# A change to a kernel

A Trainium2 kernel in raw Bass. Each change is traced through the code before it is run; then its result is given, and at the end why.

## The inputs

From the reference program:

~~~python
D_MODEL = 1024
BATCH = 1
SEQ = 512
DEPTH = 1
HEAD_DIM = 64
ROPE_THETA = 10000.0
RMS_EPS = 1e-6
NEG_INF = -1e30
Q_BLOCK = 64
A_HEADS = 8
IDX_HEADS = 8
IDX_DIM = 32
DSA_TOPK_MAX = 256
B_HEADS = 8
B_KV_HEADS = 2
B_GROUP = B_HEADS // B_KV_HEADS
CMP_LEN = 32
CMP_STRIDE = 16
CMP_HIDDEN = 128
SLC_LEN = 64
SLC_TOPN = 16
WINDOW = 512
N_GROUPS = 4
EXPERTS_PER_GROUP = 8
N_EXPERTS = N_GROUPS * EXPERTS_PER_GROUP
TOP_K_INNER = 2
D_EXPERT = 256
MOE_BLOCK = 256
IN_SPLITS = (A_HEADS * HEAD_DIM, HEAD_DIM, HEAD_DIM, IDX_HEADS * IDX_DIM, IDX_DIM, IDX_HEADS,
             B_HEADS * HEAD_DIM, 6 * B_KV_HEADS * HEAD_DIM, 3 * B_HEADS, D_MODEL, D_MODEL)
IN_WIDTH = sum(IN_SPLITS)
SPLIT_POINTS = tuple(int(v) for v in np.cumsum(IN_SPLITS)[:-1])
DEPTH_2 = 2
MIX_WIDTH = D_MODEL
ATT_WIDTH = MIX_WIDTH // 2
FOURIER_WIDTH = MIX_WIDTH - ATT_WIDTH
N_HEADS = 8
HEAD_DIM_2 = ATT_WIDTH // (2 * N_HEADS)
V_HEAD_DIM = 2 * HEAD_DIM_2
N_FGROUPS = 4
Q_BLOCK_2 = 128
def setup_inputs(seed=0):
    out = dict(first_inputs(seed))
    for name, value in second_inputs(seed + 1).items():
        if name != "x":
            out[name + "_2"] = value
    return out
def setup_inputs(seed=0):
    import zlib
    import numpy as np
    out = dict(_drawn_inputs(seed))
    spreads = {}
    factors = {'pe_k': 8.0,
     'b_group': 8.0,
     'b_expert': 8.0,
     'norm_final': 2.699,
     'ln_in_g_2': 5.126,
     'ln_in_b_2': 3.022,
     'subln_g_2': 38.45,
     'b_f_2': 34.529,
     'ln1_g_2': 3.953,
     'ln1_b_2': 3.587,
     'ln2_g_2': 3.871,
     'ln2_b_2': 10.131}
    for name, (base, spread) in spreads.items():
        noise = np.random.default_rng([zlib.crc32(name.encode()), seed]).standard_normal(out[name].shape)
        drawn = base * np.exp(spread * noise) if base else spread * noise
        out[name] = jnp.asarray(drawn.astype(out[name].dtype))
    for name, factor in factors.items():
        out[name] = (out[name] * factor).astype(out[name].dtype)
    return out
~~~

## The kernel

This version passes the check below. Parts that the changes do not touch are left out, as marked.

~~~python
from contextlib import ExitStack
import math
import numpy as np
import concourse.bass as bass
from concourse import mybir
F32 = mybir.dt.float32
F32R = mybir.dt.float32r
I32 = mybir.dt.int32
U32 = mybir.dt.uint32
ALU = mybir.AluOpType
ACT = mybir.ActivationFunctionType
AX = mybir.AxisListType.X
P = 128
S = 512
D = 1024
NT = S // P
# ... lines 17 to 35 left out
        self.pos = 0
# ... lines 37 to 58 left out
    def __init__(self, e, sem, n=0):
        self.e, self.sem, self.n = e, sem, n
    def wait(self, back=0):
        if self.n > back:
            self.e.wait_ge(self.sem, self.n - back)
    def inc(self, inst):
        inst.then_inc(self.sem, 1)
        self.n += 1
# ... lines 67 to 69 left out
    chunks, at, twins = [], {}, {}
    def add(name, w, kt, ks, cols, cw, rows="(k p) n -> p k n"):
# ... lines 72 to 112 left out
        loads.append((i, cells, max((held[c] for c in cells if c in held), default=None)))
# ... lines 114 to 119 left out
def halves_places(n, apart, whole):
    place, before, last, r = [], [], {}, 0
    for i in range(n):
# ... lines 123 to 128 left out
        place.append(s)
        before.append(last.get(s))
        last[s] = i
    return place, before
def build_program(nc, io):
    with ExitStack() as ctx:
        sems = {}
        goes_on = {
            "ya0": ("x0", 16), "ya1": ("x1", 16), "ya2": ("x2", 16), "ya3": ("x3", 16),
            "ya4": ("gs0", 80), "ya5": ("gs1", 80), "h22": ("gs0", 64), "h23": ("gs1", 64), "ya6": ("gs2", 64), "ya7": ("gs3", 64), "h20": ("gl0", 64), "h21": ("gl1", 64),
            "g2": ("g1", 16), "wf": ("g1", 32), "gF": ("pos", 16), "bf": ("pos", 32), "gL": ("pe", 32), "gO": ("pe", 64),
            "wr": ("w1k", 16), "sg": ("w1k", 48), "br": ("w1v", 16), "c1": ("w1v", 48), "x": ("invf", 16), "gD": ("invf", 32),
# ... lines 141 to 147 left out
            "n_s": ("cp_dup", 4), "n_h": ("cp_w2", 4), "n_l": ("cp_w1", 2), "spl_h": ("gns", 1), "spl": ("rt_sin", 2), "w_mm": ("pj_a", 10),
            "w_h": ("pj_v", 10), "w_l": ("gt_sig", 16), "uc_h": ("mc", 2), "uc_l": ("n1_xn", 4), "uf_h": ("cp2", 2), "uf_l": ("ptc", 2),
            "fold": ("cm", 4),
            "ff_s": ("tk", 99), "ff_u": ("rq_v", 0), "ff_h": ("cv", 10), "ff_l": ("ve0", 0),
        }
        products = [("pj", 15), ("gt", 8), ("mg", 8), ("wout", 6)]
# ... lines 154 to 160 left out
        def sem(name):
            name = goes_on.get(name, (name,))[0]
            if name not in sems:
                sems[name] = ctx.enter_context(nc.semaphore("s_" + name))
            return sems[name]
        def at(name, n=0):
            return sem(name), goes_on.get(name, (name, 0))[1] + n
        M = Memory(nc)
        ti = M.place(I32, 96)
        bank = [ctx.enter_context(nc.psum_tensor(f"b{i}", [P, 512], F32)) for i in range(8)]
# ... lines 171 to 173 left out
        chunks, CH, twins = weight_chunks(io)
# ... lines 175 to 195 left out
        PJ = M.f(4, 2240)
        RT = M.f(12, 128)
        RTr = [RT[:, i, :].rearrange("p (t d) -> p t d", t=4) for i in range(12)]
        SN, CS, NSN, NCS = RTr[4], RTr[5], RTr[6], RTr[7]
# ... lines 200 to 203 left out
        invf = M.f(32)
        posf = M.f(4)
        M8 = M.f(3, 8)
        GNS = M.f(4, 24)
        M.line()
        AT0 = M.pos
        TM = M.f(4, 1024)
        TM1 = M.pos
# ... lines 212 to 219 stand in the diff
        KQ = M.pos
        kI = M.r(512)
        qI = [M.r(512) for _ in range(2)]
        hI = [M.r(512) for _ in range(2)]
        RL = [TM[:, 2, 0:512], TM[:, 3, 0:512], TM[:, 2, 512:1024], TM[:, 3, 512:1024]]
# ... lines 225 to 240 left out
        M.pos = KQ
        KS = [M.f(512) for _ in range(3)]
        QS = [M.f(512) for _ in range(2)]
        M.pos = HT1
        QS.append(M.f(512))
        sm = M.f(3, 8)
        M.pos = TM1
# ... lines 248 to 252 left out
        M.pos = OAB
        OA = (M.r(4, 512), M.r(4, 512))
        OB = (M.r(4, 512), M.r(4, 512))
        M.pos = FX
# ... lines 257 to 262 left out
        M.pos = X1E
# ... lines 264 to 267 left out
        M.pos = X1E
        XTO = [(M.r(8, 128), M.r(8, 128)) for _ in range(2)]
        ATO = (M.r(2, 128), M.r(2, 128))
        M.pos = XN0
# ... lines 272 to 276 left out
        M.pos = HT0
# ... lines 278 to 283 left out
        M.pos = HT0 + 3072
# ... lines 285 to 310 left out
        M.pos = OW0
# ... lines 312 to 314 left out
        M.pos = ring0
# ... lines 316 to 318 left out
        M.pos = M.size - 3072
        gF, gL, bL = M.f(1024), M.f(1024), M.f(1024)
        M.pos = X1E
# ... lines 322 to 336 left out
        M.pos = LAY
# ... lines 338 to 355 left out
        M.pos = PT0
        c1, wf = M.f(256), M.f(512)
        M.pos = EE0 + 2048
        C1s, wfR = (M.r(256), M.r(256)), (M.r(512), M.r(512))
        M.pos = EE0
        gO, bO = M.f(1024), M.f(1024)
        M.pos = LAY
# ... lines 363 to 366 left out
        M.pos = UU0
        gD, bD = M.f(1024), M.f(1024)
        assert M.pos <= M.size
        M.pos = XS
        whi.append(M.r(1024))
        wlo.append(M.r(1024))
        EV = DUP
        Hs = X1
        def meet(e):
            met[e] = met.get(e, 0) + 4
            e.drain().then_inc(sem("meet"), 1)
            e.wait_ge(sem("meet"), met[e])
# ... lines 379 to 383 left out
        def load_chunks(e, first, end):
            for i, cells, before in LOADS:
                if not first <= i < end:
                    continue
                if before in WHOLE:
                    e.wait_ge(*at("w_used", before + 1))
                elif before is not None:
                    e.wait_ge(*at("w_lo", halved_by(before)))
                elif RING <= cells[0] < GAINS:
                    e.wait_ge(*at("w_used", CH["up0"]))
                elif GATED <= cells[0] < RING:
                    e.wait_ge(*at("mg_v", 40))
                elif cells[0] >= TAIL:
                    e.wait_ge(*at("w_used", CH["wout"]))
# ... lines 398 to 403 left out
        halved = {"hi": 0, "lo": 0}
        def hi_to(e, n):
            while halved["hi"] < n:
                i = halved["hi"]
                halved["hi"] += 1
                if i in WHOLE:
                    continue
                cell, of, n_landed = RX[i]
                e.wait_ge(*at(f"w_raw{of}", n_landed))
                if HB[i] is not None:
                    e.wait_ge(*at("w_used", HB[i] + 1))
                e.activation(flat(whi[HX[i]], i), flat(raw[cell], i), ACT.Copy).then_inc(sem("w_hi"), 1)
        def lo_to(e, n):
            while halved["lo"] < n:
                i = halved["lo"]
                halved["lo"] += 1
                if i in WHOLE:
                    continue
                e.wait_ge(*at("w_hi", halved_by(i)))
                e.tensor_tensor(flat(wlo[HX[i]], i), flat(raw[RX[i][0]], i), fr(flat(whi[HX[i]], i)), ALU.subtract).then_inc(sem("w_lo"), 1)
        def chunk(e, i):
            e.wait_ge(*at("w_lo", halved_by(i)))
            return view(whi[HX[i]], i), view(wlo[HX[i]], i)
# ... lines 427 to 430 left out
        def mm3(e, out, xh, xl, yh, yl, start, stop):
            e.matmul(out, xh, yh, start=start, stop=False, skip_group_check=True)
            e.matmul(out, xh, yl, start=False, stop=False, skip_group_check=True)
            return e.matmul(out, xl, yh, start=False, stop=stop, skip_group_check=True)
        def gemm_tail(e, name, units, xhi, xlo, banks, behind):
            w = [chunk(e, i) for i, _ in units]
            for t in range(NT):
                sl = slice(t * P, t * P + P)
                for n, (i, ks) in enumerate(units):
                    hi, lo = w[n]
                    for kk, k in enumerate(ks):
                        end = n == len(units) - 1 and kk == len(ks) - 1
                        m = mm3(e, bank[banks[t]][:, :], xhi[:, k, sl], xlo[:, k, sl], hi[:, kk, :], lo[:, kk, :], False, end)
                    if t == 3:
                        m.then_inc(sem("w_used"), 1)
# ... lines 446 to 455 stand in the diff
                        k = 2 * s + kk
                        for t in range(NT):
                            if k == 0:
                                free(e, j, t)
                            sl = slice(t * P, t * P + P)
                            m = mm3(e, bank[banks[j][t]][:, 0:width], xhi[:, k, sl], xlo[:, k, sl], hi[:, kk, :], lo[:, kk, :], k == 0, k == kt - 1)
                            if k == kt - 1 and t < 3:
                                m.then_inc(sem("mm_" + name), 1)
                    m.then_inc(sem("w_used"), 1)
                    if after:
                        after(e, j * (kt // 2) + s)
                if last:
                    ss = range(kt // 2 - last, kt // 2)
                    gemm_tail(e, name, [(c0 + j * (kt // 2) + s, (2 * s, 2 * s + 1)) for s in ss], xhi, xlo, banks[j], behind)
        def tok_done(e, name, c0, kt, j, t):
            if t < 3:
                e.wait_ge(*at("mm_" + name, 3 * j + t + 1))
            else:
                e.wait_ge(*at("w_used", c0 + (j + 1) * (kt // 2)))
        def gemm_feat(e, name, c0, xhi, xlo, kt, bs, free, after=None):
            for s in range(kt // 4):
                hi, lo = chunk(e, c0 + s)
                for kk in range(4):
                    k = 4 * s + kk
                    for f in range(2):
                        if k == 0:
                            free(e, f)
                        sl = slice(f * P, f * P + P)
                        m = mm3(e, bank[bs[f]][:, :], hi[:, kk, sl], lo[:, kk, sl], xhi[:, k, :], xlo[:, k, :], k == 0, k == kt - 1)
                        if k == kt - 1 and f == 0:
                            m.then_inc(sem("mm_" + name), 1)
                m.then_inc(sem("w_used"), 1)
                if after:
                    after(e, s)
        def feat_halves(e, name, c0, xhi, xlo, bs, u, amid):
            w = [chunk(e, c0), chunk(e, c0 + 1)]
            for half in range(2):
                c = slice(256 * half, 256 * half + 256)
                e.wait_ge(*at("tr_lo", 8 * u + 4 * half + 4))
                for f, k in [(f, k) for f in range(2) for k in range(8)] if half == 0 else [(f, k) for k in range(8) for f in range(2)]:
                    hi, lo = w[k // 4]
                    sl = slice(f * P, f * P + P)
                    m = mm3(e, bank[bs[f]][:, c], hi[:, k % 4, sl], lo[:, k % 4, sl], xhi[:, k, c], xlo[:, k, c], k == 0, k == 7)
# ... lines 499 to 502 left out
            m.then_inc(sem("w_used"), 2)
        def turn_pe(e, u, t, src, banks):
            for g in range(2):
                b = banks[2 * (t % 2) + g]
                if t > 1:
                    e.wait_ge(*(at("tr_lo", 8 * u + 2 * (t - 2) + g + 1) if u < 2 else at("tr_v", 8 * (u - 2) + 2 * (t - 2) + g + 1)))
                for k in range(4):
                    m = e.transpose(bank[b][:, k * P:k * P + P], src[:, (4 * g + k) * P:(4 * g + k + 1) * P], ident)
                m.then_inc(sem("tr_pe"), 1)
        def turn_act(e, u, t, hi, banks):
            for g in range(2):
                pv = bank[banks[2 * (t % 2) + g]][:, :].rearrange("p (k n) -> p k n", k=4)
                e.wait_ge(*at("tr_pe", 8 * u + 2 * t + g + 1))
                e.activation(hi[:, 4 * g:4 * g + 4, t * P:t * P + P], pv, ACT.Copy).then_inc(sem("tr_hi"), 1)
        def turn_dve(e, u, t, hi, lo, banks):
            for g in range(2):
                pv = bank[banks[2 * (t % 2) + g]][:, :].rearrange("p (k n) -> p k n", k=4)
                h, l = hi[:, 4 * g:4 * g + 4, t * P:t * P + P], lo[:, 4 * g:4 * g + 4, t * P:t * P + P]
                e.wait_ge(*at("tr_hi", 8 * u + 2 * t + g + 1))
                e.tensor_tensor(l, pv, fr(h), ALU.subtract).then_inc(sem("tr_lo"), 1)
        def gained_act(e, n, t, hi, banks):
            for g in range(2):
                e.wait_ge(*at("tr_pe", 8 * (n + 2) + 2 * t + g + 1))
                if g == 0:
                    e.wait_ge(*at("tr_lo", 8 * (n + 2) + 2 * t))
                for k in range(4):
                    m = e.activation(EV[g][:, k * P:k * P + P], bank[banks[2 * (t % 2) + g]][:, k * P:k * P + P], ACT.Identity,
# ... lines 530 to 536 left out
        def gained_lo(e, n, t, hi, lo):
            for g in (1, 0):
                h, l = hi[:, 4 * g:4 * g + 4, t * P:t * P + P], lo[:, 4 * g:4 * g + 4, t * P:t * P + P]
                e.wait_ge(*(at("tr_h1", 4 * n + t + 1) if g else at("tr_hi", 16 + 4 * n + t + 1)))
                e.tensor_tensor(l, EV[g].rearrange("p (k n) -> p k n", k=4), fr(h), ALU.subtract).then_inc(sem("tr_lo"), 1)
        def settle(e, n, t, g, b):
            e.wait_ge(*at("tr_pe", 8 * (n + 2) + 2 * t + 2))
# ... lines 544 to 547 left out
        def rms_square(e, u, t, x, st, scr):
            if u + t > 0:
                e.wait_ge(*at("rms_sq", SQUARES[u] + t))
            e.activation(scr, x[:, t, :], ACT.Square, accum_out=st[:, 8 + t:9 + t]).then_inc(sem("rms_sq"), 1)
# ... lines 552 to 589 left out
        def vector_layer_norm(e, n, before, hi, lo, chunk_to):
            for t in range(NT):
# ... lines 592 to 596 left out
                if t > 0:
                    gained_lo(e, n, t - 1, hi, lo)
                if t == 2:
                    lo_to(e, chunk_to)
            gained_hi(e, n, 3, hi)
            gained_lo(e, n, 3, hi, lo)
        def scalar_layer_norm(e, n, hi, banks, chunk_to):
            for t in range(NT):
                if t > 0:
                    gained_act(e, n, t - 1, hi, banks)
                if t == 2:
                    hi_to(e, chunk_to)
                ln_apply(e, n, t)
            gained_act(e, n, 3, hi, banks)
        def turns(e, n, banks):
            def one(t):
                e.wait_ge(*at("ln_ap", 4 * n + t + 1))
                turn_pe(e, n + 2, t, Hs[:, t, :], banks)
# ... lines 615 to 630 left out
            for p0, p1, col in ((64, 128, 0), (32, 64, 1), (64, 96, 2)):
                c.wait()
                c.inc(e.memset(mneg[p0:p1, col:col + 1], -1.0))
            c.wait()
            c.inc(e.memset(eps[:, 0:1], -0.5))
# ... lines 636 to 682 stand in the diff
        C2 = float(np.frombuffer(np.uint32(np.frombuffer(np.float32(C2).tobytes(), np.uint32)[0] & 0xFFFFF000).tobytes(), np.float32)[0])
        C3 = float(np.float32(2 * math.pi - 6.28125 - C2))
        def proj_out(e, j, t):
            dst, src = PJ[:, t, 448 * j:448 * j + 448], bank[PJB[j][t]][:, 0:448]
            tok_done(e, "pj", CH["proj"], 8, j, t)
            if t % 2:
                e.tensor_copy(dst, src).then_inc(sem("pj_v"), 1)
            else:
                e.activation(dst, src, ACT.Copy).then_inc(sem("pj_a"), 1)
# ... lines 692 to 707 left out
        def ix_cols(h):
            return PJ[:, :, KI:KI + 32] if h < 0 else PJ[:, :, QI + 32 * h:QI + 32 * h + 32]
# ... lines 710 to 719 left out
        def tensor_index(e, i):
# ... lines 721 to 729 left out
            for h in ix_pairs(i - 2):
# ... lines 731 to 735 left out
                for t in range(NT):
# ... lines 737 to 752 left out
        def vector_index(e, i):
            if i == -1:
                proj_landed(e, 3)
                e.wait_ge(*at("rt", 22))
                c = Chain(e, *at("ix_rope"))
                rope(e, c, PJ[:, :, KI:KI + 32], 1, 16, CS[:, :, 0:32:2], SN[:, :, 0:32:2], TM)
                rope(e, c, PJ[:, :, QI:QI + 256], 8, 16, CS[:, :, 0:32:2], SN[:, :, 0:32:2], TM)
            for h in ix_pairs(i - 4):
                for qt in (1, 2, 3) if h >= 0 else ():
                    n = 3 * h + qt - 1
                    w = (qt + 1) * P
                    wcol = PJ[:, qt, WI + h:WI + h + 1]
# ... lines 765 to 783 left out
        WA = [AC[:, q, 0:(q + 2) * P] for q in range(3)]
        WB = [TM[:, q, 0:(q + 2) * P] for q in range(3)]
        def vector_topk(e, r):
            src, dst = (WA, WB) if r % 2 == 0 else (WB, WA)
# ... lines 788 to 796 left out
            for q in range(3) if r < 16 else ():
                e.wait_ge(*at("tk", 6 * r + q + 1))
                e.match_replace(dst[q], M8[:, q, :], src[q], -3e38).then_inc(sem("tk"), 1)
        def gpsimd_compress(e, s):
            for kvh in range(2):
                q, col = 2 * s + kvh, KVB + 128 * s + 64 * kvh
                e.wait_ge(*(at("ix_tr", 9) if s == 0 else at("cp_tr", q - 1)))
                doubled(e, q % 2, PJ[:, :, col:col + 64], 64, 2).then_inc(sem("cp_dup"), 1)
# ... lines 805 to 871 left out
        def tensor_queries(e, pr):
# ... lines 873 to 876 left out
            for t in range(NT):
                m = e.transpose(bank[pr % 2][:, t * P:t * P + P], PJ[:, t, QB + P * pr:QB + P * pr + P], ident)
# ... lines 879 to 884 left out
        def tensor_block_scores(e, pr):
            e.wait_ge(*at("cq_n", pr + 1))
            e.wait_ge(*at("cp_k", 4))
            for t in range(NT):
# ... lines 889 to 892 left out
        def tensor_block_turn(e):
            e.wait_ge(*at("cv", 10))
            e.wait_ge(*at("cq_n", 4))
            for kvh in range(2):
                for t in range(NT):
# ... lines 898 to 917 left out
        def vector_block_scores(e):
# ... lines 919 to 922 left out
            for t in range(NT):
# ... lines 924 to 947 left out
        def tensor_proj(e):
            def free(e, j, t):
                if j in PJ_BEFORE:
                    b = PJ_BEFORE[j]
                    e.wait_ge(*at("pj_v" if t % 2 else "pj_a", 2 * b + t // 2 + 1))
# ... lines 953 to 959 stand in the diff
                        e.wait_ge(*at("pj_v" if f else "pj_a", 9 + fp))
                    else:
                        e.wait_ge(*at("gt_sig", 2 * (fp - 2) + f + 1))
                def after_feat(e, s, fp=fp):
                    u = 2 * fp + s
# ... lines 965 to 978 left out
                        tensor_block_scores(e, 2)
                        tensor_block_scores(e, 3)
                    elif u == 9:
                        tensor_block_turn(e)
                    elif u in (14, 15):
# ... lines 984 to 997 stand in the diff
                if u in IX:
                    scalar_index(e, IX[u])
            e.dma_start(W1[0], io["w1_k"].rearrange("(j p) c -> p j c", p=P)).then_inc(sem("w1k"), 16)
            e.dma_start(W1[1], io["w1_v"].rearrange("(j p) c -> p j c", p=P)).then_inc(sem("w1v"), 16)
            e.dma_start(w2[:, 0, :], io["w2_k"]).then_inc(sem("w2"), 16)
# ... lines 1003 to 1007 left out
            for u in range(16):
                hi_to(e, min(c0 + u + HL, c0 + 16))
                if u % 2 == 1:
                    for f in range(2):
# ... lines 1012 to 1014 left out
                        else:
                            e.wait_ge(*at("w_used", c0 + u + 1))
# ... lines 1017 to 1023 left out
                elif u == 1:
                    proj_landed(e, 5)
                    e.activation(GNS, PJ[:, :, GB:GB + 24], ACT.Sigmoid).then_inc(sem("gns"), 1)
# ... lines 1027 to 1030 left out
                elif u in (4, 5):
                    scalar_queries(e, 2 * u - 8)
                    scalar_queries(e, 2 * u - 7)
                elif u == 7:
                    scalar_block_exp(e)
# ... lines 1036 to 1051 stand in the diff
                c.inc(e.tensor_scalar(r1, r1, 12582912.0, None, ALU.add))
                c.wait()
                c.inc(e.tensor_scalar(r1, r1, -12582912.0, None, ALU.add))
                c.wait()
                c.inc(e.scalar_tensor_tensor(out=dst, in0=r1, scalar=-6.28125, in1=RT[:, 0, :], op0=ALU.mult, op1=ALU.add))
                c.wait()
                c.inc(e.scalar_tensor_tensor(out=dst, in0=r1, scalar=-C2, in1=dst, op0=ALU.mult, op1=ALU.add))
                c.wait()
                c.inc(e.scalar_tensor_tensor(out=dst, in0=r1, scalar=-C3, in1=dst, op0=ALU.mult, op1=ALU.add))
                c.wait()
# ... lines 1062 to 1072 stand in the diff
                if u in IX:
                    vector_index(e, IX[u])
            c0 = CH["gates"]
            for u in range(16):
                lo_to(e, min(c0 + u + HL, c0 + 16))
# ... lines 1078 to 1083 left out
        def gpsimd_proj(e):
# ... lines 1085 to 1091 left out
            e.wait_ge(*at("rt", 22))
# ... lines 1093 to 1097 left out
            for col, nh, cs, sn in ((QA, 4, NCS, NSN), (QA + 256, 4, NCS, NSN), (KA, 1, CS, SN), (KVB + 256, 2, CS, SN), (KVB + 512, 2, CS, SN)):
                rope(e, c, PJ[:, :, col:col + 64 * nh], nh, 32, cs, sn, TG)
            e.wait_ge(*at("cq_tr", 4))
            for col in (QB, QB + 256):
                rope(e, c, PJ[:, :, col:col + 256], 4, 32, NCS, NSN, TG)
# ... lines 1103 to 1107 left out
        for r in range(4):
            for br_ in range(2):
                branches.append((4 + r, 1 + 2 * (r // 2) + br_, 4 + r, br_ == 0, br_ == 1, (r // 2, r % 2) if br_ == 0 else None, (1 + br_) * 8 + 2 * r))
# ... lines 1111 to 1124 left out
        def att_dup(e, n):
# ... lines 1126 to 1128 left out
            doubled(e, n % 2, PJ[:, :, c:c + 64], 64, 2).then_inc(sem("aq_dup"), 1)
        def att_turn(e, p):
# ... lines 1131 to 1143 left out
            for t in range(NT):
                x = dup_tile(n % 2, 64, 2, t) if k == "kv" else PJ[:, t, c:c + P]
# ... lines 1146 to 1158 left out
        def att_pv(e, k):
            b, qt, w, x = att_tile(k)
            _, kv, pr, first, last, cmp_, _ = branches[b]
# ... lines 1162 to 1293 left out
        def tensor_merge(e):
            c0 = CH["branch"]
            for i in range(4):
                o = 4 * (i % 2)
                def free(e, f, i=i, x=1):
# ... lines 1299 to 1305 left out
            def behind(t):
# ... lines 1307 to 1312 left out
        def scalar_merge(e):
# ... lines 1314 to 1328 left out
            e.dma_start(X1, xv).then_inc(sem("x"), 16)
            e.dma_start(g2, io["norm_ffn"].partition_broadcast(P)).then_inc(sem("g2"), 16)
            e.dma_start(wg, io["w_group"].rearrange("(p k) n -> p k n", p=P)).then_inc(sem("wr"), 16)
            e.dma_start(we, io["w_expert"].rearrange("(p k) n -> p k n", p=P)).then_inc(sem("wr"), 16)
            e.dma_start(br[:, 0:4], io["b_group"].partition_broadcast(P)).then_inc(sem("br"), 16)
            e.dma_start(br[:, 4:36], io["b_expert"].partition_broadcast(P)).then_inc(sem("br"), 16)
            hi_to(e, CH["wout"] + 8)
        def vector_merge(e):
            c0 = CH["branch"]
            for i in range(4):
# ... lines 1339 to 1342 left out
                for f in range(2):
                    k = 2 * i + f
                    c = Chain(e, *at("mg_v", 5 * k))
                    e.wait_ge(*(at("mm_mg", 2 * i + 1) if f == 0 else at("w_used", c0 + 2 * i + 1)))
                    c.inc(e.tensor_tensor(MM[f][:, 0, :], bank[o + f][:, :], g[:, f, :], ALU.mult))
                    e.wait_ge(*(at("mm_mg", 2 * i + 2) if f == 0 else at("w_used", c0 + 2 * i + 2)))
# ... lines 1349 to 1374 left out
        def scalar_normed_turn(e, t):
            e.wait_ge(*at("tr_pe", 8 + 2 * t + 1))
# ... lines 1377 to 1379 left out
        def vector_normed_turn(e, t):
            e.wait_ge(*at("tr_pe", 8 + 2 * t + 2))
            if t > 1:
                e.wait_ge(*at("lg_mm", t - 1))
            e.tensor_copy(H2T[t % 2][:, 4:8, :], bank[2 * (t % 2) + 1][:, :].rearrange("p (k n) -> p k n", k=4)).then_inc(sem("tr_lo"), 2)
        def tensor_normed_turn(e, t):
            e.wait_ge(*at("n2_x", 4 + t + 1))
            for g in range(2):
                b = 2 * (t % 2) + g
                if t > 1:
                    e.wait_ge(*at(("tr_hi", "tr_lo")[g], 8 + 2 * (t - 1)))
                for k in range(4):
                    m = e.transpose(bank[b][:, k * P:k * P + P], XN2[t][:, (4 * g + k) * P:(4 * g + k + 1) * P], ident)
                m.then_inc(sem("tr_pe"), 1)
        def tensor_logits(e, t):
            e.wait_ge(*at("tr_hi", 8 + 2 * t + 2))
            e.wait_ge(*at("tr_lo", 8 + 2 * t + 2))
# ... lines 1397 to 1410 left out
        def normed(e, t):
            e.wait_ge(*at("rms_rs", 4 + t + 1))
            e.wait_ge(*at("tr_pe", 8 + 2 * t + 2))
# ... lines 1414 to 1640 left out
        def gpsimd_route(e):
# ... lines 1642 to 1654 left out
            e.iota(ti[:, 48:56], pattern=[[1, 8]], base=0, channel_multiplier=8).then_inc(sem("rt_io"), 1)
            e.iota(ti[:, 56:58], pattern=[[P, 2]], base=0, channel_multiplier=1).then_inc(sem("rt_io"), 1)
# ... lines 1657 to 1695 left out
        def tensor_experts(e):
# ... lines 1697 to 1706 left out
            def gate_up(c, s):
# ... lines 1708 to 1718 left out
                m.then_inc(sem("w_used"), 1)
# ... lines 1720 to 1729 left out
            def down(c):
# ... lines 1731 to 1736 left out
                for f in range(2):
# ... lines 1738 to 1741 left out
                    m.then_inc(sem("w_used"), 1)
# ... lines 1743 to 1759 left out
        def scalar_experts(e):
            def tokens(c):
# ... lines 1762 to 1764 left out
                if c >= 2:
                    e.wait_ge(*at("w_used", CH[f"up{c - 2}"] + 4))
                e.activation(XT[i], pv, ACT.Copy).then_inc(sem("mo_th"), 1)
            tokens(0)
            for c in range(NEXP + 1):
                if c > 0:
                    e.wait_ge(*at("mo_at", c))
                    if c >= 3:
                        e.wait_ge(*at("w_used", CH[f"down{c - 3}"] + 2))
                    e.activation(AT[(c - 1) % 2], bank[6][:, 0:2 * CAP].rearrange("p (k n) -> p k n", k=2), ACT.Copy).then_inc(sem("mo_ah"), 1)
                if c < NEXP:
                    i = c % 2
                    e.wait_ge(*at("w_used", CH[f"up{c}"] + 4))
# ... lines 1778 to 1782 left out
                if c > 0:
                    d, i = c - 1, (c - 1) % 2
                    e.wait_ge(*at("w_used", CH[f"down{d}"] + 2))
# ... lines 1786 to 1789 left out
            e.wait_ge(*at("w_used", CH["mix0"]))
            e.dma_start(gF, io["norm_final"].partition_broadcast(P)).then_inc(sem("gF"), 16)
            e.dma_start(gL, io["ln_in_g_2"].partition_broadcast(P)).then_inc(sem("gL"), 16)
            e.dma_start(bL, io["ln_in_b_2"].partition_broadcast(P)).then_inc(sem("gL"), 16)
# ... lines 1794 to 1839 left out
        def over(e, body):
# ... lines 1841 to 1843 left out
            many = e.value_load(ti[0:1, 60:61], min_val=0, max_val=NOVER)
# ... lines 1845 to 1853 left out
            meet(e)
        def tensor_over(e, j):
            hi, lo = XTO[j % 2]
# ... lines 1857 to 1862 left out
            for s in range(6):
                e.wait_ge(*at("ov_wl", 6 * j + s + 1))
                wh, wl = [over_view(x, s) for x in OWR[s % 2]]
                if s < 4:
                    for kk in range(2):
                        k = 2 * s + kk
                        m = mm3(e, bank[0][:, :], hi[:, k, :], lo[:, k, :], wh[:, kk, :], wl[:, kk, :], k == 0, k == 7)
# ... lines 1870 to 1876 left out
                if s >= 4:
                    f = s - 4
                    for n in range(2):
                        cs_ = slice(512 * n, 512 * n + 512)
                        m = mm3(e, bank[2 + n][:, :], ATO[0][:, f, :], ATO[1][:, f, :], wh[:, 0, cs_], wl[:, 0, cs_], f == 0, f == 1)
# ... lines 1882 to 1913 left out
        def gpsimd_over(e, j):
            c = NEXP + j
            e.indirect_dma_start(XG[0], None, H2, table(0, P, c), bounds_check=S - 1, oob_is_err=False).then_inc(sem("ov_in"), 16)
            for s in range(6):
                if s >= 2:
                    e.wait_ge(*at("ov_wl", 6 * j + s - 1))
                if s < 4:
                    for kk in range(2):
                        k = 2 * s + kk
                        e.indirect_dma_start(OW[s % 2][:, kk, :], None, wg_rows,
                                             bass.IndirectOffsetOnAxis(OIi[:, j, k:k + 1].bitcast(U32), 0)).then_inc(sem(f"ov_w{s % 2}"), 16)
                else:
                    e.indirect_dma_start(OW[s % 2].rearrange("p a b -> p (a b)"), None, wd_rows,
                                         bass.IndirectOffsetOnAxis(OIi[:, j, 4 + s:5 + s].bitcast(U32), 0)).then_inc(sem(f"ov_w{s % 2}"), 16)
# ... lines 1928 to 1934 stand in the diff
            def turn(t):
                e.wait_ge(*at("ln_ap", t + 1))
                turn_pe(e, 2, t, X1[:, t, :], B03)
            turn(0)
            turn(1)
            feat_halves(e, "fh0", CH["mix0"], NHhi, NHlo, (4, 5), 2, lambda f: turn(2 + f))
            meet(e)
        def scalar_final(e):
            for t in range(NT):
                e.dma_start(YA[2 * t], Y2[t * P:t * P + P, :]).then_inc(sem(f"ya{2 * t}"), 16)
            e.dma_start(LNT, io["c_lnT"]).then_inc(sem("lnT"), 16)
            hi_to(e, CH["mix0"] + HL)
            for i in range(12):
                if 0 <= i - 2 < 4:
                    e.wait_ge(*at("f_sum", i - 1))
                    rms_square(e, 2, i - 2, X1, st3, scr3)
                if 0 <= i - 6 < 4:
                    ln_apply(e, 0, i - 6)
                if 0 <= i - 8 < 4:
                    if i == 8:
                        e.wait_ge(*at("lnT", 16))
                    gained_act(e, 0, i - 8, NHhi, B03)
            hi_to(e, CH["mix0"] + 1 + HL)
            meet(e)
        def vector_final(e):
            lo_to(e, CH["mix0"] + HL)
# ... lines 1961 to 1981 left out
            lo_to(e, CH["mix0"] + 1 + HL)
            meet(e)
        def gpsimd_final(e):
# ... lines 1985 to 1993 left out
            meet(e)
# ... lines 1995 to 2025 left out
        def job_done(e, l, j):
            if j in by_used:
                e.wait_ge(*at("w_used", CH[f"mix{l}"] + by_used[j]))
# ... lines 2029 to 2046 left out
        def block_job(e, l, j, halfway):
# ... lines 2048 to 2051 left out
            for tt in range(2 if kind == "V" else 1):
                for s in range(2):
                    if (tt if kind == "V" else s) == 1 and (kind != "V" or s == 0):
                        halfway()
                    hi, lo = chunk(e, c0 + s)
                    for kk in range(4):
                        k = 4 * s + kk
                        if kind == "V":
                            sl = slice((2 * (n % 2) + tt) * P, (2 * (n % 2) + tt) * P + P)
                            m = mm3(e, o[:, 256 * tt:256 * tt + 256], NHhi[:, k, sl], NHlo[:, k, sl], hi[:, kk, :], lo[:, kk, :], k == 0, k == 7)
                        else:
                            sl = slice((n % 2) * P, (n % 2) * P + P)
                            m = mm3(e, o[:, :], hi[:, kk, sl], lo[:, kk, sl], NHhi[:, k, :], NHlo[:, k, :], k == 0, k == 7)
                    if not first and s == 0 and (kind != "V" or tt == 1):
                        m.then_inc(sem("w_used"), 1)
            return m
        def tensor_job(e, l, j, s=0, halfway=no_wait):
# ... lines 2069 to 2078 left out
            elif kind == "C":
                e.wait_ge(*at("uf_l", 4 * l + n + 1))
                for i in range(4):
                    sl = slice(i * P, i * P + P)
                    w = [x[:, i // 2, n * P:n * P + P] for x in WC]
                    m = mm3(e, o[:, sl], UF[0][:, n, sl], UF[1][:, n, sl], w[0], w[1], True, True)
            elif kind == "D":
                job_left(e, l, f"C{n}")
                for i in range(4):
                    if i % 2 == 0:
                        hi, lo = chunk(e, CH[f"dft{l}"] + i // 2)
                    sl = slice(i * P, i * P + P)
# ... lines 2091 to 2099 left out
            if j in by_used:
                m.then_inc(sem("w_used"), 2 if kind == "D" else 1)
# ... lines 2102 to 2202 left out
        def tensor_mixer(e, l):
# ... lines 2204 to 2206 left out
            for cs in range(2):
                e.wait_ge(*at("qk0_l", 4 * l + cs + 1))
                mm3(e, bank[4 + cs][:, :], C1s[0][:, cs * P:cs * P + P], C1s[1][:, cs * P:cs * P + P], wfR[0], wfR[1], True, True).then_inc(sem("w_mm"), 1)
# ... lines 2210 to 2223 left out
        def q0_done(e, l, x):
            if x == 0:
                e.wait_ge(*at(f"mm_fh{l}", 1))
            elif x == 1:
                e.wait_ge(*at("w_used", CH[f"mix{l}"] + 2))
            elif x == 2:
                e.wait_ge(*at(f"mm_k{l}", 1))
            else:
                e.wait_ge(*at("w_used", CH[f"mix{l}"] + 4))
        def scalar_mixer(e, l):
# ... lines 2234 to 2236 left out
            e.dma_start(LPm, io["lam_params_2"][l].partition_broadcast(P)).then_inc(sem("lp"), 16)
# ... lines 2238 to 2257 left out
            for s in range(NST + 3):
# ... lines 2259 to 2261 left out
                if 12 <= s < 16:
                    g = s - 12
                    e.wait_ge(*at("fold", 4 * (4 * l + g) + 4))
# ... lines 2265 to 2418 left out
        def tensor_wo(e, l):
            c0 = CH[f"wo{l}"]
            def wo_chunk(n):
                j, k0 = n // 4, WO_K[n % 4]
                hi, lo = chunk(e, c0 + n)
                for kk in range(2):
# ... lines 2425 to 2429 left out
                    for t in range(NT):
                        sl = slice(t * P, t * P + P)
# ... lines 2432 to 2434 left out
                m.then_inc(sem("w_used"), 1)
# ... lines 2436 to 2447 left out
            behind, amid = turns(e, 1 + 2 * l, B47)
# ... lines 2449 to 2451 left out
        def scalar_wo(e, l):
# ... lines 2453 to 2457 left out
            e.dma_start(gO, io["ln1_g_2"][l:l + 1, :].rearrange("a n -> (a n)").partition_broadcast(P)).then_inc(sem("gO"), 16)
            e.dma_start(bO, io["ln1_b_2"][l:l + 1, :].rearrange("a n -> (a n)").partition_broadcast(P)).then_inc(sem("gO"), 16)
# ... lines 2460 to 2464 left out
        def residual(e, name, c0, kt, j, t, banks):
# ... lines 2466 to 2469 left out
            e.scalar_tensor_tensor(out=d, in0=d, scalar=ALPHA, in1=bank[banks[t]][:, :], op0=ALU.mult, op1=ALU.add).then_inc(sem("res_" + name), 1)
# ... lines 2471 to 2489 left out
        def tensor_ffn(e, l):
# ... lines 2491 to 2504 left out
            behind, amid = turns(e, 2, B03) if l == 0 else (no_wait, no_wait)
# ... lines 2506 to 2509 left out
        def scalar_ffn(e, l):
            e.dma_start(gD, io["ln2_g_2"][l:l + 1, :].rearrange("a n -> (a n)").partition_broadcast(P)).then_inc(sem("gD"), 16)
            e.dma_start(bD, io["ln2_b_2"][l:l + 1, :].rearrange("a n -> (a n)").partition_broadcast(P)).then_inc(sem("gD"), 16)
            for i in range(11):
                o, c0 = 4 * (i % 2), CH[f"gu{l}"] + 4 * i
                hi_to(e, c0 + 1 + HL)
                for f in range(2):
                    n = 22 * l + 2 * i + f
                    if f == 1:
                        e.wait_ge(*at("w_used", c0 + 2))
# ... lines 2520 to 2538 left out
        def vector_ffn(e, l):
            for i in range(11):
                o, c0 = 4 * (i % 2), CH[f"gu{l}"] + 4 * i
                lo_to(e, c0 + 3 + HL)
                for f in range(2):
                    n = 22 * l + 2 * i + f
                    e.wait_ge(*(at(f"mm_up{l}", i + 1) if f == 0 else at("w_used", c0 + 4)))
# ... lines 2546 to 2558 left out
            last = lambda e, t: residual(e, f"dn{l}", c0, 22, 1, t, B47)
# ... lines 2560 to 2589 left out
        def sync_out(e):
# ... lines 2591 to 2595 left out
            e.wait_ge(*at("out", 16 * NT))
# ... lines 2597 to 2697 left out
    io = {n: nc.dram_tensor("in_" + n, a.shape, mybir.dt.from_np(a.dtype), kind="ExternalInput").ap() for n, a in arrays.items()}
# ... lines 2699 to 2702 left out
~~~

## The check

Each version is built for the chip and then run in the instruction-level simulator with its race detector on. The run must end, and the outputs must be finite and agree with the reference within bounds. A version can fail by a data race, a semaphore race, a deadlock, NaN or inf, wrong values, a read of memory that it has not written, or a refusal by the build. The simulator fills memory that was never written with NaN and refuses most reads of bytes that still belong to an earlier tile.

## Change 1, to the kernel above

~~~diff
--- before.py
+++ after.py
@@ -212,8 +212,8 @@
         HThi, HTlo = M.r(8, 512), M.r(8, 512)
         HT1 = M.pos
         X = M.f(4, 1024)
-        XN1 = [PJ[:, 0, 0:1024], PJ[:, 1, 0:1024]]
-        g1, scr1 = PJ[:, 2, 0:1024], PJ[:, 3, 0:1024]
+        XN1 = [PJ[:, t, 0:1024] for t in range(4)]
+        g1, scr1 = PJ[:, 0, 1024:2048], PJ[:, 1, 1024:2048]
         st1 = M.f(16)
         M.pos = HT1
         AC = M.f(3, 512)
@@ -446,10 +446,10 @@
                 if t < 3:
                     m.then_inc(sem("mm_" + name), 1)
                 behind(t)
-        def gemm_tok(e, name, c0, xhi, xlo, kt, width, banks, free, after=None, tail=0, behind=None):
+        def gemm_tok(e, name, c0, xhi, xlo, kt, width, banks, free, after=None, tail=0, behind=None, head=0):
             for j in range(len(banks)):
                 last = tail if j == len(banks) - 1 else 0
-                for s in range(kt // 2 - last):
+                for s in range(0 if j else head, kt // 2 - last):
                     i = c0 + j * (kt // 2) + s
                     hi, lo = chunk(e, i)
                     for kk in range(2):
@@ -636,47 +636,63 @@
         xv = io["x"].rearrange("(t p) n -> p t n", p=P)
         B03 = (0, 1, 2, 3)
         B47 = (4, 5, 6, 7)
+        HEAD = 3
         def sync_norm1(e):
+            for t in (0, 2):
+                e.dma_start(X[:, t, :], xv[:, t, :]).then_inc(sem(f"x{t}"), 16)
+        def scalar_norm1(e):
+            e.dma_start(g1, io["norm_mix"].partition_broadcast(P)).then_inc(sem("g1"), 16)
             for t in (1, 3):
                 e.dma_start(X[:, t, :], xv[:, t, :]).then_inc(sem(f"x{t}"), 16)
-        def scalar_norm1(e):
-            for t in (0, 2):
-                e.dma_start(X[:, t, :], xv[:, t, :]).then_inc(sem(f"x{t}"), 16)
-            e.dma_start(g1, io["norm_mix"].partition_broadcast(P)).then_inc(sem("g1"), 16)
-            for i in range(8):
-                if i < 4:
-                    e.wait_ge(*at(f"x{i}", 16))
-                    rms_square(e, 0, i, X, st1, scr1)
-                if 0 <= i - 4:
-                    turn_act(e, 0, i - 4, HThi, B03)
-            meet(e)
+            e.dma_start(ti[:, 0:4], io["c_pos"]).then_inc(sem("pos"), 16)
+            e.dma_start(invf, io["c_invf"]).then_inc(sem("invf"), 16)
+            for t in range(NT):
+                e.wait_ge(*at(f"x{t}", 16))
+                rms_square(e, 0, t, X, st1, scr1)
+            for t in range(NT):
+                turn_act(e, 0, t, HThi, B47)
+                if t < HEAD:
+                    hi_to(e, t + 1)
         def vector_norm1(e):
-            for i in range(8):
+            for i in range(6):
                 if 0 <= i - 1 < 4:
                     rms_mean(e, 0, i - 1, st1)
-                if 0 <= i - 2 < 4:
+                if 0 <= i - 2:
                     t = i - 2
                     e.wait_ge(*at("rms_rs", t + 1))
                     if t == 0:
                         e.wait_ge(*at("g1", 16))
-                    if t > 1:
-                        e.wait_ge(*at("tr_pe", 2 * (t - 2) + 2))
-                    e.scalar_tensor_tensor(out=XN1[t % 2], in0=X[:, t, :], scalar=st1[:, t:t + 1], in1=g1,
+                    e.scalar_tensor_tensor(out=XN1[t], in0=X[:, t, :], scalar=st1[:, t:t + 1], in1=g1,
                                            op0=ALU.mult, op1=ALU.mult).then_inc(sem("n1_xn"), 1)
-                if 0 <= i - 4:
-                    turn_dve(e, 0, i - 4, HThi, HTlo, B03)
-            meet(e)
+            for t in range(NT):
+                turn_dve(e, 0, t, HThi, HTlo, B47)
+                if t < HEAD:
+                    lo_to(e, t + 1)
         def gpsimd_norm1(e):
             e.wait_ge(*at("const", 8))
             for t in range(NT):
                 rms_root(e, 0, t, st1)
-            meet(e)
         def tensor_norm1(e):
             e.wait_ge(*at("const", 8))
+            w = []
+            def first_products(t):
+                e.wait_ge(*at("tr_lo", 2 * t + 2))
+                sl = slice(t * P, t * P + P)
+                for s in range(HEAD):
+                    if t == 0:
+                        w.append(chunk(e, CH["proj"] + s))
+                    hi, lo = w[s]
+                    for kk in range(2):
+                        k = 2 * s + kk
+                        m = mm3(e, bank[PJB[0][t]][:, 0:448], HThi[:, k, sl], HTlo[:, k, sl], hi[:, kk, :], lo[:, kk, :], k == 0, False)
+                    if t == 3:
+                        m.then_inc(sem("w_used"), 1)
             for t in range(NT):
                 e.wait_ge(*at("n1_xn", t + 1))
-                turn_pe(e, 0, t, XN1[t % 2], B03)
-            meet(e)
+                turn_pe(e, 0, t, XN1[t], B47)
+                if t > 0:
+                    first_products(t - 1)
+            first_products(3)
         PJB = [B03, B47, B03, B47, B47]
         PJ_BEFORE = {2: 0, 3: 1, 4: 3}
         C2 = float(np.float32(2 * math.pi - 6.28125))
@@ -953,7 +969,7 @@
             def after(e, u):
                 if u in IX:
                     tensor_index(e, IX[u])
-            gemm_tok(e, "pj", CH["proj"], HThi, HTlo, 8, 448, PJB, free, after)
+            gemm_tok(e, "pj", CH["proj"], HThi, HTlo, 8, 448, PJB, free, after, head=HEAD)
             for fp in range(8):
                 def free_feat(e, f, fp=fp):
                     if fp < 2:
@@ -984,14 +1000,12 @@
                         att_turn(e, u - 14)
                 gemm_feat(e, "gt", CH["gates"] + 2 * fp, HThi, HTlo, 8, ((4, 5), (6, 7))[fp % 2], free_feat, after_feat)
         def scalar_proj(e):
-            e.dma_start(ti[:, 0:4], io["c_pos"]).then_inc(sem("pos"), 16)
-            e.dma_start(invf, io["c_invf"]).then_inc(sem("invf"), 16)
-            hi_to(e, 3)
-            e.wait_ge(*at("rt", 21))
-            e.activation(RT[:, 4, :], RT[:, 2, :], ACT.Sin).then_inc(sem("rt_sin"), 1)
-            e.activation(RT[:, 5, :], RT[:, 3, :], ACT.Sin).then_inc(sem("rt_sin"), 1)
             for u in range(20):
                 hi_to(e, u + HL)
+                if u == 8:
+                    e.wait_ge(*at("rt", 21))
+                    e.activation(RT[:, 4, :], RT[:, 2, :], ACT.Sin).then_inc(sem("rt_sin"), 1)
+                    e.activation(RT[:, 5, :], RT[:, 3, :], ACT.Sin).then_inc(sem("rt_sin"), 1)
                 if u % 4 == 3:
                     proj_out(e, u // 4, 0)
                     proj_out(e, u // 4, 2)
@@ -1036,16 +1050,16 @@
                 elif u == 9:
                     scalar_block_turn(e)
         def vector_proj(e):
-            lo_to(e, 1)
             c = Chain(e, *at("rt"))
-            e.wait_ge(*at("pos", 16))
-            c.inc(e.tensor_copy(posf, ti[:, 0:4]))
-            e.wait_ge(*at("invf", 16))
-            for t in range(NT):
-                c.wait()
-                c.inc(e.tensor_scalar(RTr[0][:, t, :], invf, posf[:, t:t + 1], None, ALU.mult))
+            def angles():
+                e.wait_ge(*at("pos", 16))
+                c.inc(e.tensor_copy(posf, ti[:, 0:4]))
+                e.wait_ge(*at("invf", 16))
+                for t in range(NT):
+                    c.wait()
+                    c.inc(e.tensor_scalar(RTr[0][:, t, :], invf, posf[:, t:t + 1], None, ALU.mult))
             r1 = RT[:, 1, :]
-            for dst, off, add in ((RT[:, 2, :], 0.0, 0.0), (RT[:, 3, :], 0.25, math.pi / 2)):
+            def fold(dst, off, add):
                 c.wait()
                 c.inc(e.tensor_scalar(r1, RT[:, 0, :], 1.0 / (2 * math.pi), off, ALU.mult, ALU.add))
                 c.wait()
@@ -1062,11 +1076,17 @@
                 c.inc(e.tensor_scalar(dst, dst, add, 3.1415925, ALU.add, ALU.min))
                 c.wait()
                 c.inc(e.tensor_scalar(dst, dst, -3.1415925, None, ALU.max))
-            lo_to(e, 3)
-            e.wait_ge(*at("rt_sin", 2))
-            c.inc(e.tensor_scalar(RT[:, 6:8, :], RT[:, 4:6, :], -0.125, None, ALU.mult))
             for u in range(20):
                 lo_to(e, u + HL)
+                if u == 4:
+                    angles()
+                elif u == 5:
+                    fold(RT[:, 2, :], 0.0, 0.0)
+                elif u == 6:
+                    fold(RT[:, 3, :], 0.25, math.pi / 2)
+                elif u == 8:
+                    e.wait_ge(*at("rt_sin", 2))
+                    c.inc(e.tensor_scalar(RT[:, 6:8, :], RT[:, 4:6, :], -0.125, None, ALU.mult))
                 if u % 4 == 3:
                     proj_out(e, u // 4, 1)
                     proj_out(e, u // 4, 3)
@@ -1928,7 +1948,7 @@
             e.wait_ge(*at("ov_y", 2 * j + 2))
             e.indirect_dma_start(Y2, table(1, P, c), YS[0][:, :], None, bounds_check=2 * S - 1, oob_is_err=False).then_inc(sem("ov_out"), 16)
         def sync_final(e):
-            e.wait_ge(*at("meet", 16))
+            e.wait_ge(*at("meet", 12))
             for t in range(NT):
                 e.dma_start(YA[2 * t + 1], Y2[S + t * P:S + t * P + P, :]).then_inc(sem(f"ya{2 * t + 1}"), 16)
         def tensor_final(e):
~~~

### Trace

1. The diff, hunk by hunk.
   - `XN1` becomes four slices `PJ[:, t, 0:1024]`. `g1` and `scr1` move to `PJ[:, 0, 1024:2048]` and `PJ[:, 1, 1024:2048]`.
   - `gemm_tok` gains `head`, so group j = 0 starts at s = head.
   - norm1: the x DMAs swap queues, and the `pos` and `invf` DMAs move here. All four `meet(e)` calls go, the turns use banks 4..7, `hi_to`/`lo_to` run between turns, and TensorE gets `first_products` into banks 0..3.
   - `tensor_proj` passes `head=HEAD`, which is 3.
   - `scalar_proj` drops `hi_to(e, 3)` and moves the two Sin calls to u = 8.
   - `vector_proj` drops `lo_to(e, 1)` and `lo_to(e, 3)`. The angle work becomes `angles` and `fold`, run at u = 4, 5 and 6, with the multiply by -0.125 at u = 8.
   - `sync_final` waits meet 12 instead of 16.

2. `PJ` aliasing. Each row has 2240 columns, so 1024:2048 fits. Does `proj_out` overwrite `XN1` while TensorE still reads it? Its j = 0 write to columns 0:448 waits `mm_pj` or `w_used`. Those increments sit on k = 7 matmuls issued after all four `turn_pe` calls, and the Trainium skill's TensorE page states that matmuls, transposes among them, complete in program order. `g1` is last read by the VectorE instruction that raises `n1_xn` to 4, which precedes the last transpose. `scr1` is last written under `rms_sq`, which feeds the statistics behind that same `n1_xn`. All three are ordered before j = 0, and the writes to columns from 1024 up come later still, at j = 2.

3. Banks. Transposes use 4..7 and the first products use `PJB[0]` = 0..3. Group j = 1 takes 4..7 with no wait in `free`, since 1 is not in `PJ_BEFORE`. Does it meet a late `turn_dve` read? `first_products(3)` waits `tr_lo` 8, the last of those reads, and each `turn_dve` follows its `tr_hi`. That is ordered.

4. Accumulation in banks 0..3. The start flag is set at k = 0 of s = 0. Then k = 1..5 run in the head, and k = 6, 7 run in `gemm_tok` with start False. Each bank holds one group. `w_used` rises by one for each of s = 0, 1, 2 at t = 3, then to 4 at s = 3, so `tok_done` for t = 3 still finds 4. The counts agree.

5. The order of the waits in the new head. The TensorE program unrolls as `turn_pe(0)`, `turn_pe(1)`, `first_products(0)`, `turn_pe(2)`, `first_products(1)`, `turn_pe(3)`, `first_products(2)`, `first_products(3)`. The cause is `if t > 0: first_products(t - 1)` placed after the turn of the same t.
   - After `turn_pe(1)`, `tr_pe` reaches 4.
   - `first_products(0)` waits `tr_lo` 2. Then, with t = 0, it runs `w.append(chunk(e, CH["proj"] + s))` for s = 0, 1, 2.
   - `chunk` does `e.wait_ge(*at("w_lo", halved_by(i)))`, so the third append needs chunk 2 halved into both parts.

6. Who halves chunk 2? ScalarE, after the squares, runs:
   - t = 0: `turn_act(0)` waits `tr_pe` 1 and 2, then `hi_to(e, 1)`.
   - t = 1: `turn_act(1)` waits `tr_pe` 3 and 4, then `hi_to(e, 2)`.
   - t = 2: `turn_act(2)` waits `tr_pe` 8·0 + 2·2 + 0 + 1 = 5, then `hi_to(e, 3)`.

   The `w_hi` increment for chunk 2 therefore stands behind `tr_pe` 5. VectorE mirrors it: `turn_dve(2)` waits `tr_hi` 5 before `lo_to(e, 3)`, whose subtraction for chunk 2 itself waits `w_hi` for that chunk.

7. Who raises `tr_pe` to 5? Only g = 0 of `turn_pe(2)`, which stands after `first_products(0)` on TensorE's own stream. A wait that is not met stops that stream, and the LDWEIGHTS pull-ahead the skill describes does not move transposes past earlier matmuls. The cycle is: TensorE waits `w_lo` for chunk 2; VectorE waits `tr_hi` 5; ScalarE waits `tr_pe` 5; TensorE would supply it only after its wait.

8. Can chunk 2 be ready by another route? `hi_to` and `lo_to` advance by the shared counter `halved`, in program order, and no printed call before norm1 raises it. The old code made its first calls, `hi_to(e, 3)` and `lo_to(e, 1)`, only in proj. `scalar_proj` calls `hi_to(e, u + HL)` with no base, which puts the projection at chunk 0. Could chunk 2 be in `WHOLE`, needing no halving? `gemm_tok` has always taken these chunks through `chunk`, which returns `whi`/`wlo` views that `hi_to` and `lo_to` fill only for chunks outside `WHOLE`. `halved_by` is left out. As a count of non-whole chunks up to i it gives 3 for chunk 2, while `w_lo` stands at 2. The number of half slots is also left out, but the cycle does not depend on it.

9. Does the stall hold on every timing? After ScalarE finishes `hi_to(e, 2)` and VectorE `lo_to(e, 2)`, TensorE has run the s = 0 and s = 1 products for token tile 0, with `tr_pe` = 4, `tr_hi` = 4, `tr_lo` = 4 and two halved chunks. Nothing that GpSimd or the DMA queues can still run in this state increments `tr_pe` or `w_lo`. No timing escapes it.

10. The remaining places.
    - `rt` counts 1 + 4 + 2·8 = 21, then 22 with the multiply by -0.125. At u = 8 ScalarE runs its `hi_to` before waiting `rt` 21, so that reordering alone would not lock.
    - Each meet adds 4, so one fewer turns 16 into 12.
    - The `pos` and `invf` DMAs keep their own semaphores and waits.

11. Forecast: step 7 names a cycle met on every schedule, in norm1, before any output. No race was found on the printed lines, and the stall comes first. The run should stop with TensorE on `w_lo` for chunk 2, ScalarE on `tr_pe` 5 and VectorE on `tr_hi` 5. The one reservation is the unprinted `halved_by` and setup lines.

Verdict before the run: it deadlocks (chance of passing: 4 in 100).

### Result

The version deadlocked.

~~~text
DeadlockException: Deadlock detected!
simulate(): machine quiescent with 36 timeline(s) still parked — deadlock:
  core 0 I-14543: parked on SemWait { wait: SyncWait { sync_type: semaphore, id: 157, ant_name: Some("s_tr_pe"), wait_mode: sem_ge_imm, wait_value: Some(5), wait_reg: None }, receive_overhead_ns: 8 }
  core 0 I-17933: parked on SemWait { wait: SyncWait { sync_type: semaphore, id: 205, ant_name: Some("s_tr_hi"), wait_mode: sem_ge_imm, wait_value: Some(5), wait_reg: None }, receive_overhead_ns: 7 }
[cut]
~~~

## Trying a fix

Steps 5 to 7 found this cycle. The message shows `s_tr_pe` at 5, ScalarE's `turn_act(2)`, and `s_tr_hi` at 5, VectorE's `turn_dve(2)`; the rest is cut. Both engines must halve chunk 2 before those turns, since `first_products(0)` precedes `turn_pe(2)`.

~~~diff
--- before.py
+++ after.py
@@ -653,5 +653,5 @@
                 turn_act(e, 0, t, HThi, B47)
                 if t < HEAD:
-                    hi_to(e, t + 1)
+                    hi_to(e, min(t + 2, HEAD))
         def vector_norm1(e):
             for i in range(6):
@@ -668,5 +668,5 @@
                 turn_dve(e, 0, t, HThi, HTlo, B47)
                 if t < HEAD:
-                    lo_to(e, t + 1)
+                    lo_to(e, min(t + 2, HEAD))
         def gpsimd_norm1(e):
             e.wait_ge(*at("const", 8))
~~~

With the patch, two chunks are halved after turn 0 and the third after turn 1, which needs only `tr_pe` 4. TensorE can then finish `first_products(0)` and issue `turn_pe(2)`. No increment count changes. The main risk is `HB[2]`: if it named chunk 0, ScalarE would wait for a `w_used` raised only at t = 3. Likely three half slots exist. Unprinted memory overlaps exposed by the removed meets remain a smaller risk. Chance of passing: 77 in 100.

The patched version passed the check.

The pass confirms that halving chunk 2 after turn 1 ends the stall, and makes two half slots unlikely; the patched version was not run on a chip. It is a cure: the missing order is supplied and the early products stay. Chunk 1 is now halved before turn 1's copies, earlier than the cycle needs. Delaying `first_products(0)` until after `turn_pe(2)` was another place to mend. The guess at three half slots rested on left-out lines.

## Why change 1 failed

The rule comes from the code: an engine's later instructions cannot satisfy its own earlier wait. Before the change, `meet(e)` put every turn ahead of the first `chunk` call, and no halving call stood between turns. The Trainium skill's page on debugging hangs names unsatisfiable semaphore waits as a cause of kernel hangs, so a chip would hang as well (not run).

The trace in hindsight. Steps 5 to 7 decided it: TensorE's unrolled order, the two halving streams, and the single supplier of `tr_pe` 5. The counts hold on recounting: 21 `rt` increments (1 + 4 + 2·8) and meet 12.

The doubt in step 8, that chunk 2 might need no halving, rested on the left-out `halved_by` and `WHOLE`. The stall, and its end once chunk 2 was halved a turn earlier, settle it. The absence of other increments in step 9 rested on printed lines only. No second fault was named, and none showed in the run. The aliasing and bank orders closed in steps 2 to 4 also stand in the patched version.

To carry over. When preparation work is spread between steps of a pipeline on several engines, unroll every stream and check that each consumer's whole demand (here all three chunks at token tile 0) is produced before any step that waits on that consumer's later instructions.
